# A change to a kernel

A Trainium2 kernel in raw Bass. Each change is traced through the code before it is run; then its result is given, and at the end why.

## The inputs

From the reference program:

~~~python
D_MODEL = 1024
BATCH = 1
SEQ = 256
DEPTH = 1
N_META = 16
CONV_WIDTH = 3
D_CONV = D_MODEL
CONV_GROUPS = 16
SB_HEAD_DIM = 64
SB_HEADS = 16
D_ATTN = SB_HEADS * SB_HEAD_DIM
N_BRANCH = 2
D_IN = 3 * D_CONV + 3 * D_ATTN + N_BRANCH * D_MODEL
D_FF = 2816
Q_BLOCK = 128
RMS_EPS = 1e-6
DEPTH_2 = 2
SSD_WIDTH = D_MODEL
SSD_HEAD_DIM = 64
SSD_HEADS = SSD_WIDTH // SSD_HEAD_DIM
SSD_GROUPS = 2
SSD_HEADS_PER_GROUP = SSD_HEADS // SSD_GROUPS
SSD_STATE = 64
SSD_CONV = 4
SSD_CHUNK = 128
SSD_CONV_DIM = SSD_WIDTH + 2 * SSD_GROUPS * SSD_STATE
GLA_HEADS = 8
GLA_VALUE_WIDTH = D_MODEL
GLA_KEY_WIDTH = D_MODEL // 2
GLA_HEAD_K = GLA_KEY_WIDTH // GLA_HEADS
GLA_HEAD_V = GLA_VALUE_WIDTH // GLA_HEADS
GLA_GATE_RANK = 16
GLA_GATE_NORMALIZER = 16.0
GLA_CHUNK = 64
EVEN_SPLITS = (SSD_WIDTH, SSD_CONV_DIM, SSD_HEADS, GLA_KEY_WIDTH, GLA_KEY_WIDTH, GLA_VALUE_WIDTH, GLA_GATE_RANK, GLA_VALUE_WIDTH)
EVEN_IN_WIDTH = sum(EVEN_SPLITS)
MOBA_HEADS = 16
MOBA_HEAD_DIM = 64
def setup_inputs(seed=0):
    out = dict(first_inputs(seed))
    for name, value in second_inputs(seed + 1).items():
        if name != "x":
            out[name + "_2"] = value
    return out
def setup_inputs(seed=0):
    import zlib
    import numpy as np
    out = dict(_drawn_inputs(seed))
    spreads = {}
    factors = {'b_gate': 7.532,
     'even_norm_2': 3.858,
     'even_conv_b_2': 6.131,
     'even_ssd_norm_2': 7.505,
     'even_gate_b_2': 5.795,
     'even_gla_norm_2': 8.0,
     'odd_norm_2': 8.0,
     'final_norm_2': 20.306,
     'even_d_skip_2': 22.345}
    for name, (base, spread) in spreads.items():
        noise = np.random.default_rng([zlib.crc32(name.encode()), seed]).standard_normal(out[name].shape)
        drawn = base * np.exp(spread * noise) if base else spread * noise
        out[name] = jnp.asarray(drawn.astype(out[name].dtype))
    for name, factor in factors.items():
        out[name] = (out[name] * factor).astype(out[name].dtype)
    return out
~~~

## The kernel

This version passes the check below. Parts that the changes do not touch are left out, as marked.

~~~python
from contextlib import ExitStack
import numpy as np
import concourse.bass as bass
from concourse import mybir
F32 = mybir.dt.float32
F32R = mybir.dt.float32r
I32 = mybir.dt.int32
ALU = mybir.AluOpType
ACT = mybir.ActivationFunctionType
AX_X = mybir.AxisListType.X
P = 128
D = 1024
KT = D // P
META = 16
L = 256
T = META + L
TA = META - 2
TC = TA - 2
NA = T - TA
FF = 2816
FT = FF // P
HEADS = 16
EPS = 1e-6
E_Z, E_XS, E_B, E_C, E_DT, E_Q, E_K, E_V, E_LR, E_G = 0, 1024, 2048, 2176, 2304, 2320, 2832, 3344, 4368, 4384
LR_ROW = 32
SEG = ((0, 0, TA), (NA, 128, 128), (NA + T - 128, 256, 256))
ZC = NA + (T - 128) + (T - 256)
CC = 256 + 128
# ... lines 29 to 88 left out
BPC = 8
CW = BPC * P
STREAM = tiles_of_stream()
FIRST_BLOCK, FIRST_OUT = {}, {}
# ... lines 93 to 102 left out
PARAMS = {}
NPARAM = 0
# ... lines 105 to 108 left out
    PARAMS[_name] = NPARAM
    NPARAM += _n
RAW = 4
RING = 4
V_BANKS = {("v", 0): (0, 1, 2), ("v", 1): (3, 4, 5)}
BANK_OF, EARLIER = [], []
# ... lines 115 to 120 left out
def build(nc, xT, params, weights, masks, gate_w2, out, scratch):
    with ExitStack() as ctx:
# ... lines 123 to 125 left out
        def S(name):
            if name not in sems:
                sems[name] = ctx.enter_context(nc.semaphore(name))
            return sems[name]
# ... lines 130 to 138 left out
        prm = sb("params", NPARAM)
        msk = sb("masks", MASK_COLS)
        gw2 = sb("gate_w2", 512)
        rinv = sb("rinv", T)
        rpost = sb("rinv_post", T)
        rcol = sb("rinv_by_token", 4)
        arena = sb("arena", ARENA)
        acol = sb("decay_rate", 2)
        scans = sb("dt_and_cumsum", 256)
        ps = ctx.enter_context(nc.psum_tensor("ps", [P, 8, 512], F32))
        def v3(ap, n):
            return ap.rearrange("p (a b) -> p a b", a=n)
        xhi, xlo, H = v3(xhi_t[:], KT), v3(xlo_t[:], KT), v3(h_t[:], KT)
# ... lines 152 to 156 left out
        def mask(name):
            o, n = MASKS[name]
            return msk[:, o:o + n]
        def pcol(name, i=0):
            c = PARAMS[name] + i
            return prm[:, c:c + 1]
        class Area:
            def __init__(self, at=0):
                self.at = at
            def __call__(self, *shape):
                n = int(np.prod(shape))
                ap = arena[:, self.at:self.at + n]
                self.at += n
                assert self.at <= ARENA, self.at
                if len(shape) == 2:
                    ap = ap.rearrange("p (a b) -> p a b", a=shape[0])
                if len(shape) == 3:
                    ap = ap.rearrange("p (a b c) -> p a b c", a=shape[0], b=shape[1])
                return ap
# ... lines 176 to 193 left out
        A4 = Area(KT * T)
        fu = A4(2, NA)
        fcv = A4(2, L)
        fgl = A4(2, L)
        fy = A4(2, L)
        A5 = Area()
# ... lines 200 to 206 stand in the diff
        th = A5(2, L)
# ... lines 208 to 238 stand in the diff
        mqp = A9(2, L)
        mzs = A9(4, L)
        mz = A9(2, L)
# ... lines 242 to 244 left out
        mo = A9(2, L)
        SSB = 7
        def bank(n):
            return ps[:, n, :]
# ... lines 249 to 252 left out
            def sig(self, ins, name, k=1):
                ins.then_inc(S(name), k)
                self.n[name] = self.n.get(name, 0) + k
                self.last = (name, self.n[name])
                return ins
            def step(self, ins):
                return self.sig(ins, self.own)
            def settle(self):
                if self.last:
                    self.eng.wait_ge(S(self.last[0]), self.last[1])
        def need(eng, name, n):
            if n > 0:
                eng.wait_ge(S(name), n)
        freed = {}
        parts = 0
        for s_, i_, b_, n_ in STREAM:
# ... lines 269 to 282 left out
                    if f <= c * BPC + BPC - 1 < f + BLOCKS_OF[tile]]
        taken = {}
        cnt = {}
# ... lines 286 to 292 stand in the diff
                cnt[name] = cnt.get(name, 0) + 1
                taken[FIRST_OUT[s_, i_] + o] = (name, cnt[name])
        HALF = {t: n for n, t in enumerate((s_, i_) for s_, i_, b_, n_ in STREAM if s_ in ("eb", "ec", "ex", "ez", "eg"))}
        CONVS = [t for t in HALF if t[0] in ("eb", "ec", "ex")]
# ... lines 297 to 299 left out
        def _(sp_):
# ... lines 301 to 309 left out
            for i in OUT_ORDER[0::2]:
                sp_.wait_ge(S("final"), OUT_ORDER.index(i) + 1)
# ... lines 312 to 314 left out
        def _(pool):
# ... lines 316 to 331 left out
            for i in range(FT):
# ... lines 333 to 335 left out
                      "gelu_scaled")
                pool.wait_ge(S("ffn_hi"), i + 1)
# ... lines 338 to 360 stand in the diff
                pool.wait_ge(S("out_taken"), K_TAKEN[p])
                need(pool, "gla_o", p - 1)
# ... lines 363 to 366 left out
                for e in range(2):
                    rows = slice(64 * e, 64 * e + 64)
                    g.settle()
                    g.step(nc.gpsimd.tensor_tensor(qg[rows, k, e, :], eg[rows, k, :], e_q[rows, k, :], ALU.mult))
# ... lines 371 to 380 stand in the diff
        def _(act):
            a = Steps(act, "act_step")
# ... lines 383 to 386 left out
            act.dma_start(prm[:], params).then_inc(S("load_params"), 16)
# ... lines 388 to 399 left out
            def feed(tile):
                for _ in chunk_of(tile):
                    split_hi()
            def x_high_of(kt, gain, t0, base):
                if base is not None:
                    act.wait_ge(S("h_ready"), base + kt + 1)
# ... lines 406 to 412 left out
            def inverse_rms(dst, width, total, nth, src=None, cols=None):
                act.wait_ge(S("sums_ready"), nth)
# ... lines 415 to 419 left out
            one = mask("one")
# ... lines 421 to 423 left out
            act.dma_start(gw2[:], gate_w2).then_inc(S("load_gate"), 16)
# ... lines 425 to 434 left out
            def softplus_part(p):
# ... lines 436 to 439 left out
                for e in range(2):
                    act.wait_ge(S("act_step"), a.n["act_step"] - 1)
                    a.step(A(sp[:, e, :], sp[:, e, :], ACT.Exp, scale=-1.0))
                for e in range(2):
                    act.wait_ge(S("act_step"), a.n["act_step"] - 1 + e)
# ... lines 445 to 482 left out
            def out_squares(stage, n0, t0):
# ... lines 484 to 490 left out
                act.wait_ge(S("out_ready"), FIRST_OUT[stage, KT - 1] + 1)
# ... lines 492 to 509 left out
            out_squares("fd", KT, META)
            inverse_rms(rpost[:, META:T], L, D, 4)
# ... lines 512 to 581 stand in the diff
            def gla_rms(p):
                act.wait_ge(S("gla_sums"), p + 1)
# ... lines 584 to 587 left out
                a.sig(A(orv, orv, ACT.Exp, scale=-0.5), "gla_rms")
            def gla_high(p):
# ... lines 590 to 624 stand in the diff
            feed(("eo1", 0))
            inverse_rms(rpost[:, 0:L], L, D, 6)
# ... lines 627 to 640 left out
            def soft_exp(j):
                for h in (2 * j, 2 * j + 1):
                    act.wait_ge(S("m_max"), h + 1)
                    q, s_ = h % 4, mst[:, h % 4, :]
# ... lines 645 to 656 left out
            for i in range(KT + 1):
# ... lines 658 to 665 left out
                if i >= MZ_LAG:
                    j = i - MZ_LAG
                    feed(("mz", j))
                    act.wait_ge(S("mz_half"), j + 1)
# ... lines 670 to 673 left out
            for i in range(KT):
                act.wait_ge(S("h_ready"), 3 * KT + i + 1)
# ... lines 676 to 680 left out
            for i in OUT_ORDER[1::2]:
                act.wait_ge(S("final"), OUT_ORDER.index(i) + 1)
# ... lines 683 to 685 left out
        def _(dve):
            d = Steps(dve, "dve_step")
            V = nc.vector
            nxt = [0]
            TT, STT, TS = V.tensor_tensor, V.scalar_tensor_tensor, V.tensor_scalar
# ... lines 691 to 699 left out
            def feed(tile):
                for _ in chunk_of(tile):
                    split_lo()
            def result(tile, o=0, width=NA):
                n = FIRST_OUT[tile] + o
                dve.wait_ge(S("out_ready"), n + 1)
                return bank(BANK_OF[n])[:, 0:width]
# ... lines 707 to 719 left out
            dve.wait_ge(S("rms_ready"), 1)
# ... lines 721 to 724 left out
            dve.wait_ge(S("rinv_T"), 1)
# ... lines 726 to 729 left out
            dve.wait_ge(S("zeroed"), 2)
# ... lines 731 to 846 left out
            def post_norm(nth, gain_post, gain_pre, base, t0):
                dve.wait_ge(S("rms_ready"), nth)
# ... lines 849 to 867 left out
            dve.wait_ge(S("rms_ready"), 3)
            for i in range(FT):
# ... lines 870 to 883 left out
                need(dve, "ffn_split", i - 1)
                d.sig(TT(fy[:, i % 2, :], r, fgl[:, i % 2, :], ALU.mult), "ffn_y")
# ... lines 886 to 927 stand in the diff
            d.step(TS(small2[0:16, :], scans[0:16, :], acol[0:16, 1:2], None, ALU.mult))
            d.settle()
            d.sig(V.tensor_tensor_scan(acs[0:16, :], mask("ones")[0:16, 0:L], small2[0:16, :], 0.0, ALU.mult, ALU.add),
# ... lines 931 to 957 stand in the diff
            def z_half(tile, dst):
                r = result(tile, 0, L)
# ... lines 960 to 962 left out
            def ssd_args(u):
                dve.wait_ge(S("xT_ready"), u + 1)
                d.settle()
# ... lines 966 to 978 stand in the diff
                          op0=ALU.mult, op1=ALU.add), "ssd_y")
            def gate_y(u):
# ... lines 981 to 986 left out
            def gla_args(p):
                need(dve, "sc_ready", p - 1)
                k = p % 2
                gv = gcs[:, p, :].rearrange("p (c t) -> p c t", t=64)
                d.step(TT(ka[:, k, :].rearrange("p (c t) -> p c t", t=64), gv,
                          gv[:, :, 32:33].to_broadcast([P, 4, 64]), ALU.subtract))
                d.sig(TT(kb[:, k, :].rearrange("p (c t) -> p c t", t=64), gv[:, :, 63:64].to_broadcast([P, 4, 64]),
                         gv, ALU.subtract), "gla_arg")
# ... lines 995 to 999 left out
            def gla_states(p):
                dve.wait_ge(S("kv_ready"), p + 1)
# ... lines 1002 to 1008 left out
            def gla_norm(p):
                dve.wait_ge(S("gla_rms"), p + 1)
                for hh in range(2):
                    w_ = slice(L * hh, L * hh + L)
# ... lines 1013 to 1019 left out
            def gla_low(p):
                for h in (2 * p, 2 * p + 1):
# ... lines 1022 to 1064 stand in the diff
                    z_full(("ex", u + 2), xs[:, u + 2, :], name="xsilu")
                z_half(("eg", u + 1), gs[:, (u + 1) % 4, :])
                ssd_y(u + 1)
                z_full(("ez", u + 1), zs[:, 1, :])
# ... lines 1069 to 1074 stand in the diff
            gla_states(3)
            def residual(stage, then):
                for i in range(KT):
# ... lines 1078 to 1085 left out
            dve.wait_ge(S("rms_ready"), 6)
# ... lines 1087 to 1099 left out
            dve.wait_ge(S("rms_ready"), 7)
# ... lines 1101 to 1105 left out
            dve.wait_ge(S("rinv_T"), 3)
# ... lines 1107 to 1117 left out
            def scores_max(j):
                dve.wait_ge(S("s_ready"), j + 1)
                for h in (2 * j, 2 * j + 1):
                    s_, t_ = pr[:, h % 4, :], mst[:, h % 4, :]
                    b_ = bank(4 + 2 * (j % 2) + h % 2)
                    for t in range(2):
                        w_ = slice(0, P) if t == 0 else slice(P, CC)
                        ins = V.tensor_tensor_reduce(out=s_[:, w_], in0=b_[:, w_], in1=mask("causal_neg")[:, w_],
                                                     scale=-1.0, scalar=3.0e38, op0=ALU.add, op1=ALU.min,
                                                     accum_out=t_[:, t:t + 1])
                        d.sig(ins, "m_max") if t else d.step(ins)
            def normalise(j):
# ... lines 1130 to 1134 left out
                for h in (2 * j, 2 * j + 1):
                    s_, t_ = pr[:, h % 4, :], mst[:, h % 4, :]
                    for t in range(2):
                        w_ = slice(0, P) if t == 0 else slice(P, CC)
# ... lines 1139 to 1175 left out
            dve.wait_ge(S("rms_ready"), 8)
# ... lines 1177 to 1183 left out
        def _(pe):
# ... lines 1185 to 1191 left out
            def project(tile, hi, lo, a, b, ready=None, toks=None):
                f, nb, no = FIRST_BLOCK[tile], BLOCKS_OF[tile], FIRST_OUT[tile]
                for o in range(OUTS_OF[tile]):
                    bank_free(no + o)
                step = 1 if toks is None else nb // KT
                for j in range(0, nb, step):
                    c, kt = (f + j) // BPC, j // step
                    at = (c % RING) * CW + ((f + j) % BPC) * P
                    if (f + j) % BPC == 0 or j == 0:
                        pe.wait_ge(S("lo_ready"), c + 1)
                    if ready is not None:
                        ready(kt)
                    first, last = j == 0, j + step >= nb
                    outs = [None] if toks is None else toks
                    for o, tok in enumerate(outs):
                        for n, (w_, x_) in enumerate(((whi, hi), (whi, lo), (wlo, hi))):
                            wt = w_[:, at:at + step * P]
                            s0, s1 = first and n == 0, last and n == 2
                            if tok is None:
                                ins = mm(bank(BANK_OF[no])[:, 0:b - a], wt, x_[:, kt, a:b], start=s0, stop=s1)
                            else:
                                t0, t1 = tok
                                ins = mm(bank(BANK_OF[no + o])[0:t1 - t0, 0:step * P], x_[:, kt, t0:t1], wt,
                                         start=s0, stop=s1)
                        if last:
                            ins.then_inc(S("out_ready"), 1)
                    if (f + j + step) % BPC == 0 and not last:
                        ins.then_inc(S("chunk_read"), 1)
# ... lines 1220 to 1238 left out
            def sums(base, a, b, nth):
# ... lines 1240 to 1242 left out
                ins.then_inc(S("sums_ready"), 1)
            def x_ready(base):
                return lambda kt: pe.wait_ge(S("x_split"), base + kt + 1)
            def rinv_by_token(starts, nth):
                pe.wait_ge(S("rms_ready"), nth)
# ... lines 1248 to 1257 left out
            rinv_by_token(toks3, 1).then_inc(S("rinv_T"), 1)
            for i in range(2):
                project(("v", i), xhi, xlo, 0, T, toks=toks3)
            def scores(p):
                pe.wait_ge(S("out_taken"), Q_TAKEN[p])
# ... lines 1263 to 1269 left out
            def survive(h):
# ... lines 1271 to 1276 left out
                at = (4 + h % 2) * 512 + 256 - TA
# ... lines 1278 to 1281 left out
            def attend(p):
                pe.wait_ge(S("a_ready"), 2 * p + 2)
                need(pe, "att_split", p - 1)
                for n, (c0, k0, t0) in enumerate(SEG):
                    for e in range(2):
                        rows = slice(64 * e, 64 * e + 64)
# ... lines 1288 to 1292 left out
            pe.wait_ge(S("zeroed"), 2)
# ... lines 1294 to 1325 left out
            def out_sums(nth, base, t0):
# ... lines 1327 to 1329 left out
                mm(bank(SSB)[:, 0:T - t0], ones, sq[:, KT - 1, t0:T], start=False, stop=True).then_inc(
# ... lines 1331 to 1342 left out
                project(("fd", i), fhi, flo, 0, L,
                        (lambda kt: pe.wait_ge(S("ffn_split"), kt + 1)) if i == 0 else None)
# ... lines 1345 to 1361 stand in the diff
            for t in range(2):
# ... lines 1363 to 1370 stand in the diff
                             start=t == 0, stop=t == 1, skip_group_check=True)
                ins.then_inc(S("cb_ready"), 1)
            def turn_x(u):
                pe.wait_ge(S("xsilu"), 2 + u + 1)
                need(pe, "ssd_y", u)
                for t in range(2):
                    ins = tr(bank(5)[:, P * t:P * t + P], xs[:, u, P * t:P * t + P], ident)
                ins.then_inc(S("xT_ready"), 1)
            def ssd_heads(u):
                pe.wait_ge(S("xd_ready"), u + 1)
                for h in (2 * u, 2 * u + 1):
                    pe.wait_ge(S("m_ready"), h + 1)
                    rows = slice(64 * (h % 2), 64 * (h % 2) + 64)
                    for t in range(2):
# ... lines 1385 to 1394 stand in the diff
                for t in range(2):
                    ins = tr(bank(6)[:, P * t:P * t + P], kb[:, p % 2, P * t:P * t + P], ident)
                ins.then_inc(S("klT_ready"), 1)
            def gla_scores(p):
                pe.wait_ge(S("gla_qk"), p + 1)
                pe.wait_ge(S("klt_ready"), p + 1)
                for t in range(2):
                    ins = mm(bank(6)[:, L * t:L * t + L], ka[:, p % 2, P * t:P * t + P],
                             qe[:, p % 2, :, P * t:P * t + P], start=True, stop=True)
# ... lines 1404 to 1409 stand in the diff
                    for e in range(2):
                        ins = mm(bank((6, 4)[n % 2])[64 * e:64 * e + 64, P * n:P * n + P],
                                 klt[rows, p % 2, n // 2, 64 * e:64 * e + 64], vb[rows, p % 2, n // 2, P * e:P * e + P],
                                 start=True, stop=True, skip_group_check=True)
                ins.then_inc(S("kv_ready"), 1)
            def gla_out(p):
# ... lines 1416 to 1423 left out
                             start=False, stop=n == 3, skip_group_check=True)
                ins.then_inc(S("gla_o"), 1)
# ... lines 1426 to 1457 stand in the diff
                    project(("ex", u + 3), xhi, xlo, META, T)
            gla_kv(3)
            def ssd_out(i):
# ... lines 1461 to 1467 stand in the diff
            for i in range(2, KT):
                ssd_out(i)
# ... lines 1470 to 1476 left out
            rinv_by_token(toksL, 7).then_inc(S("rinv_T"), 1)
# ... lines 1478 to 1481 left out
            def m_scores(j):
                pe.wait_ge(S("out_taken"), MQ[j])
                need(pe, "mo_ready", j - 1)
                for t in range(2):
                    for e in range(2):
                        rows = slice(64 * e, 64 * e + 64)
# ... lines 1488 to 1497 left out
            def m_attend(j):
                pe.wait_ge(S("p_taken"), 2 * j + 2)
                b_ = bank(4 + 2 * (j % 2))
                for t, (c0, c1) in enumerate(((0, L), (L, CC))):
                    for e in range(2):
                        h, rows = 2 * j + e, slice(64 * e, 64 * e + 64)
# ... lines 1504 to 1535 left out
ARENA = 17600
# ... lines 1537 to 1577 left out
    prm = np.zeros((P, NPARAM), np.float32)
# ... lines 1579 to 1597 left out
    scratch = nc.dram_tensor("decay_rows", (HEADS, L), F32).ap()
# ... lines 1599 to 1602 left out
~~~

## The check

Each version is built for the chip and then run in the instruction-level simulator with its race detector on. The run must end, and the outputs must be finite and agree with the reference within bounds. A version can fail by a data race, a semaphore race, a deadlock, NaN or inf, wrong values, a read of memory that it has not written, or a refusal by the build. The simulator fills memory that was never written with NaN and refuses most reads of bytes that still belong to an earlier tile.

## Change 1, to the kernel above

~~~diff
--- before.py
+++ after.py
@@ -200,7 +200,7 @@
         xs = A5(KT, L)
         gcs = A5(4, L)
         cb = A5(2, CC)
-        tkc = A5(2, P)
+        tkc = v3(scans[:], 2)
         e_q = A5(2, L)
         e_k = A5(2, L)
         vb = A5(2, 2, L)
@@ -208,31 +208,36 @@
         zs = A5(2, L)
         gs = A5(4, L)
         xd = A5(2, P)
-        dec = A5(2, CC)
-        bc = A5(2, 2, L)
+        dec = A5(4, CC)
+        bc = A5(2, L)
         sqy = A5(2, L)
         scr2 = A5(2, L + 4)
-        A7 = Area(A5.at)
+        sqacc = rpost[:, 0:L]
+        A10 = Area(A5.at)
+        qe = A10(2, 2, L)
+        qg = A10(2, 2, L)
+        sc = A10(2, L)
+        A7 = Area(A10.at)
         bT = A7(L)
         cT = A7(2, L)
-        sm = A7(L)
         small1 = A7(L)
         small2 = A7(L)
         acs = A7(L)
-        gtmp = A7(2, L)
         cvo = A7(L)
-        A10 = Area(A5.at)
         ka = A10(2, L)
         kb = A10(2, L)
         eg = A10(2, L)
         em = A10(L)
-        qe = A10(2, 2, L)
-        qg = A10(2, 2, L)
-        klt = A10(2, 2, P)
-        st = A10(3, P)
-        sc = A10(2, L)
+        assert A7.at == A10.at
+        assert A5.at > A4.at and A7.at <= ARENA - KT * T + 4 * L
+        sm = A7(L)
+        gtmp = A7(2, L)
+        grel = A7(2, L)
         osq = A10(512)
         orv = A10(512)
+        st = A10(3, P)
+        assert A7.at <= A10.at
+        klt = A10(2, 2, P)
         A9 = Area()
         mkT = A9(KT, L)
         mval = A9(2, D)
@@ -286,7 +291,8 @@
         for s_, i_, b_, n_ in STREAM:
             name = {"gc": "gate_raw", "ga": "gate_raw", "pc": "conv_merged", "pa": "att_merged", "wo": "mout_ready",
                     "fd": "mout_ready", "fu": "u_ready", "fg": "ffn_y", "es": "small_ready", "ez": "z_half",
-                    "eg": "z_half", "eo1": "eo1_taken", "eo2": "h_ready", "mo": "h_ready", "mz": "mz_half"}.get(s_, "out_taken")
+                    "eg": "z_half", "ev": "v_taken", "eb": "conv_in",
+                    "ec": "conv_in", "ex": "conv_in", "eo1": "eo1_taken", "eo2": "h_ready", "mo": "h_ready", "mz": "mz_half"}.get(s_, "out_taken")
             for o in range(n_):
                 if name == "h_ready" and s_ == "eo2" and i_ == 0:
                     cnt[name] = 2 * KT
@@ -338,23 +344,24 @@
                 g.settle()
                 g.sig(nc.gpsimd.tensor_tensor(flo[:, i, :], fy[:, i % 2, :], fhi[:, i, :].bitcast(F32),
                                               ALU.subtract), "ffn_split")
+            for buf in (cT, scr2[:, :, 0:3], scans[:], qe, qg, sc):
+                g.sig(nc.gpsimd.memset(buf, 0.0), "zeroed")
             add_squares(3 * KT, META)
             add_normed(KT, META)
-            pool.wait_ge(S("rms_ready"), 5)
-            g.sig(nc.gpsimd.memset(cT, 0.0), "zeroed")
-            g.sig(nc.gpsimd.memset(scr2[:, :, 0:3], 0.0), "zeroed")
-            g.sig(nc.gpsimd.memset(scans[:], 0.0), "zeroed")
-            pool.wait_ge(S("cb_taken"), 2)
-            pool.wait_ge(S("xsilu"), 2)
-            pool.wait_ge(S("bc_out"), 16)
-            for buf in (qe, qg, sc):
-                g.sig(nc.gpsimd.memset(buf, 0.0), "zeroed")
+            def gate_sum(i):
+                pool.wait_ge(S("gate_ln"), i + 1)
+                g.settle()
+                g.sig(nc.gpsimd.tensor_tensor(gtmp, gtmp, grel, ALU.add), "gate_sp")
             def ssd_weights(u):
                 for h in (2 * u, 2 * u + 1):
                     pool.wait_ge(S("decay_exp"), h + 1)
                     g.settle()
-                    g.sig(nc.gpsimd.tensor_tensor(dec[:, h % 2, :], dec[:, h % 2, :], cb[:, h // 8, :], ALU.mult),
+                    g.sig(nc.gpsimd.tensor_tensor(dec[:, h % 4, :], dec[:, h % 4, :], cb[:, h // 8, :], ALU.mult),
                           "m_ready")
+            def ssd_add(u):
+                pool.wait_ge(S("sqy_ready"), u + 1)
+                g.settle()
+                g.sig(nc.gpsimd.tensor_tensor(sqacc, sqacc, sqy[:, u % 2, :], ALU.add), "sum_part")
             def gla_products(p):
                 k = p % 2
                 pool.wait_ge(S("gla_exp"), p + 1)
@@ -371,10 +378,19 @@
                     g.settle()
                     ins = nc.gpsimd.tensor_tensor(qe[rows, k, e, :], em[rows], e_q[rows, k, :], ALU.mult)
                     g.sig(ins, "gla_qk") if e else g.step(ins)
+            gate_sum(0)
+            pool.wait_ge(S("cb_taken"), 2)
             for p in range(4):
                 ssd_weights(2 * p)
                 gla_products(p)
+                if p == 0:
+                    gate_sum(1)
+                else:
+                    ssd_add(2 * p - 1)
                 ssd_weights(2 * p + 1)
+                if p:
+                    ssd_add(2 * p)
+            ssd_add(KT - 1)
             add_squares(5 * KT, META)
             add_squares(6 * KT, META)
         @block.scalar
@@ -512,70 +528,106 @@
             split_hi()
             x_high("even_norm", META, KT)
             inverse_rms(rinv[:, META:T], L, D, 5)
-            feed(("es", 0))
-            act.wait_ge(S("small_ready"), 1)
-            a.step(A(small1[0:16, :], sm[0:16, :], ACT.Abs, bias=pcol("dt_bias")[0:16]))
-            a.step(A(acol[0:16, 0:1], pcol("a_log")[0:16], ACT.Exp))
-            a.settle()
-            a.step(A(small1[0:16, :], small1[0:16, :], ACT.Exp, scale=-1.0))
-            a.settle()
-            a.sig(A(small1[0:16, :], small1[0:16, :], ACT.Ln, bias=one[0:16]), "dt_ln")
-            def gate_log(i):
-                act.wait_ge(S("lowrank"), i + 1)
-                need(act, "decay_sum", i - 1)
+            def tap(tile, ct, dst):
+                n = CONVS.index(tile)
+                act.wait_ge(S("conv_in"), n + 1)
+                a.sig(A(dst, scr2[:, n % 2, 0:L], ACT.Identity, scale=pcol("even_conv", ct),
+                        bias=pcol("even_conv_b", ct)), "conv_tap")
+            def gate_logs(n):
+                act.wait_ge(S("lowrank"), n + 1)
+                act.wait_ge(S("gate_negated"), 1)
+                need(act, "decay_sum", 2 * n)
+                for k in range(2):
+                    b_ = bank(4)[:, L * k:L * k + L]
+                    a.step(A(gtmp[:, k, :], b_, ACT.Abs, bias=pcol("gate_b", 2 * n + k), scale=-1.0))
+                for k in range(2):
+                    b_ = bank(4)[:, L * k:L * k + L]
+                    a.step(A(grel[:, k, :], b_, ACT.Relu, bias=pcol("gate_b", 2 * n + k), scale=-1.0))
+                act.wait_ge(S("act_step"), a.n["act_step"] - 2)
+                a.step(A(gtmp, gtmp, ACT.Exp, scale=-1.0))
                 a.settle()
-                b_ = bank(4 + i % 2)[:, 0:L]
-                a.step(A(gtmp[:, i % 2, :], b_, ACT.Abs, bias=pcol("gate_b", i)))
-                a.settle()
-                a.step(A(gtmp[:, i % 2, :], gtmp[:, i % 2, :], ACT.Exp, scale=-1.0))
-                a.settle()
-                a.sig(A(gtmp[:, i % 2, :], gtmp[:, i % 2, :], ACT.Ln, bias=one), "gate_ln")
-            feed(("eb", 0))
-            gate_log(0)
-            gate_log(1)
-            feed(("ec", 0))
-            gate_log(2)
-            gate_log(3)
-            act.wait_ge(S("acs_ready"), 1)
-            act.dma_start(scratch, acs[0:16, :]).then_inc(S("bc_out"), 16)
-            def spread(u):
-                act.dma_start(bc[:, u % 2], scratch[2 * u:2 * u + 2, :].rearrange("(o h) t -> o h t", o=1)
-                              .partition_broadcast(P)).then_inc(S(f"spread{u % 2}"), 16)
+                a.sig(A(gtmp, gtmp, ACT.Ln, bias=one), "gate_ln")
             def half_tanh(tile, src):
                 if tile in CONVS:
                     act.wait_ge(S("xconv"), CONVS.index(tile) + 1)
                 else:
                     act.wait_ge(S("z_half"), taken[FIRST_OUT[tile]][1])
                 a.sig(A(th[:, HALF[tile] % 2, :], src, ACT.Tanh), "z_tanh")
+            def spread(u):
+                act.dma_start(bc, scratch[2 * u:2 * u + 2, :].rearrange("(o h) t -> o h t", o=1)
+                              .partition_broadcast(P)).then_inc(S("spread"), 16)
+            feed(("es", 0))
+            feed(("eb", 0))
+            act.wait_ge(S("small_ready"), 1)
+            a.step(A(small1[0:16, :], sm[0:16, :], ACT.Abs, bias=pcol("dt_bias")[0:16]))
+            a.step(A(small2[0:16, :], sm[0:16, :], ACT.Relu, bias=pcol("dt_bias")[0:16]))
+            a.step(A(acol[0:16, 0:1], pcol("a_log")[0:16], ACT.Exp))
+            act.wait_ge(S("act_step"), a.n["act_step"] - 2)
+            a.step(A(small1[0:16, :], small1[0:16, :], ACT.Exp, scale=-1.0))
+            a.settle()
+            a.sig(A(small1[0:16, :], small1[0:16, :], ACT.Ln, bias=one[0:16]), "dt_ln")
+            feed(("ec", 0))
+            tap(("eb", 0), 8, bT)
+            gate_logs(0)
+            act.wait_ge(S("acs_ready"), 1)
+            act.dma_start(scratch, acs[0:16, :]).then_inc(S("bc_out"), 16)
+            feed(("ex", 0))
+            tap(("ec", 0), 9, cvo)
             half_tanh(("eb", 0), bT)
+            feed(("ex", 1))
+            tap(("ex", 0), 0, xs[:, 0, :])
             half_tanh(("ec", 0), cvo)
-            for i in (0, 1):
-                feed(("ex", i))
-                half_tanh(("ex", i), xs[:, i, :])
             act.wait_ge(S("bc_out"), 16)
             spread(0)
-            spread(1)
-            def decay_exps(u):
+            feed(("eq", 0))
+            tap(("ex", 1), 1, xs[:, 1, :])
+            half_tanh(("ex", 0), xs[:, 0, :])
+            feed(("ek", 0))
+            act.wait_ge(S("rinv_T"), 2)
+            a.step(A(rcol[:, 0:1], bank(6)[:, 0:1], ACT.Copy))
+            a.step(A(rcol[:, 1:2], bank(6)[:, P:P + 1], ACT.Copy))
+            a.sig(A(tkc, bank(6)[:, 256:512].rearrange("p (a b) -> p a b", a=2), ACT.Copy), "tkc_ready")
+            a.settle()
+            half_tanh(("ex", 1), xs[:, 1, :])
+            def decays(u):
+                act.wait_ge(S("spread"), 16 * (u + 1))
+                need(act, "y_ready", u - 1)
                 for h in (2 * u, 2 * u + 1):
-                    act.wait_ge(S("decay_arg"), h + 1)
-                    a.sig(A(dec[:, h % 2, :], dec[:, h % 2, :], ACT.Exp), "decay_exp")
-                if u + 2 < KT:
-                    spread(u + 2)
+                    for t in range(2):
+                        w_ = slice(0, L) if t == 0 else slice(L, CC)
+                        a.step(A(dec[:, h % 4, w_], bc[:, h % 2, P * t:L], ACT.Relu,
+                                 bias=tkc[:, t, LR_ROW + h:LR_ROW + h + 1], scale=-1.0))
+                done = a.n["act_step"]
+                for n, h in enumerate((2 * u, 2 * u + 1)):
+                    act.wait_ge(S("act_step"), done - 2 + 2 * n)
+                    a.sig(A(dec[:, h % 4, :], dec[:, h % 4, :], ACT.Exp, scale=-1.0), "decay_exp")
+                if u + 1 < KT:
+                    spread(u + 1)
+            def take_values(p):
+                need(act, "gla_o", p - 1)
+                for o in range(2):
+                    n = FIRST_OUT["ev", p] + o
+                    act.wait_ge(S("out_ready"), n + 1)
+                    a.sig(A(vb[:, p % 2, o, :], bank(BANK_OF[n])[:, 0:L], ACT.Copy, scale=rcol[:, o:o + 1]), "v_taken")
+            def take_keys(p):
+                act.wait_ge(S("klT_ready"), p + 1)
+                need(act, "kv_ready", p - 1)
+                a.sig(A(klt[:, p % 2].rearrange("p a b -> p (a b)"), bank(6)[:, 0:L], ACT.Copy), "klt_ready")
             def ssd_high(u):
                 act.wait_ge(S("yz_ready"), u + 1)
-                need(act, "sum_part", u - 1)
+                need(act, "sum_part", u - 2)
                 a.sig(A(ehi[:, u, :], xs[:, u, :], ACT.Copy, scale=pcol("ssd_norm", u)), "ye_hi")
-                a.sig(A(sqy[:, u % 2, :], xs[:, u, :], ACT.Square), "sqy_ready")
+                a.sig(A(sqy[:, u % 2, :] if u else sqacc, xs[:, u, :], ACT.Square), "sqy_ready")
             def gla_exps(p):
                 k = p % 2
                 act.wait_ge(S("gla_arg"), p + 1)
                 need(act, "gla_qk", p)
                 need(act, "st_ready", p - 1)
-                a.step(A(em, ka[:, k, :], ACT.Exp, scale=1.0 / 16))
-                a.step(A(kb[:, k, :], kb[:, k, :], ACT.Exp, scale=1.0 / 16))
+                a.step(A(em, ka[:, k, :], ACT.Exp, scale=-1.0 / 16))
+                a.step(A(kb[:, k, :], kb[:, k, :], ACT.Exp, scale=-1.0 / 16))
                 a.settle()
-                a.step(A(ka[:, k, :], ka[:, k, :], ACT.Exp, scale=-1.0 / 16))
-                a.sig(A(eg[:, k, :], gcs[:, p, :], ACT.Exp, scale=1.0 / 16), "gla_exp")
+                a.step(A(ka[:, k, :], ka[:, k, :], ACT.Exp, scale=1.0 / 16))
+                a.sig(A(eg[:, k, :], gcs[:, p, :], ACT.Exp, scale=-1.0 / 16), "gla_exp")
             def gla_squares(p):
                 act.wait_ge(S("gla_o"), p + 1)
                 a.sig(A(osq, bank(6), ACT.Square), "gla_sq")
@@ -590,35 +642,43 @@
                 for h in (2 * p, 2 * p + 1):
                     act.wait_ge(S("gla_og"), h + 1)
                     a.sig(A(ehi[:, KT + h, :], gs[:, h % 4, :], ACT.Copy), "go_hi")
+            decays(0)
             for p in range(4):
                 u = 2 * p
-                feed(("eq", p))
-                decay_exps(u)
-                feed(("ek", p))
                 if p:
+                    feed(("eq", p))
+                    feed(("ek", p))
                     gla_squares(p - 1)
                 gla_exps(p)
                 feed(("ev", p))
+                take_values(p)
                 if p:
                     gla_rms(p - 1)
                 feed(("ez", u))
                 half_tanh(("ez", u), zs[:, 0, :])
-                decay_exps(u + 1)
+                decays(u + 1)
                 feed(("eg", u))
                 half_tanh(("eg", u), gs[:, u % 4, :])
                 if p:
                     gla_high(p - 1)
+                else:
+                    gate_logs(1)
+                take_keys(p)
                 ssd_high(u)
                 if p < 3:
                     feed(("ex", u + 2))
+                    tap(("ex", u + 2), u + 2, xs[:, u + 2, :])
                     half_tanh(("ex", u + 2), xs[:, u + 2, :])
                 feed(("ez", u + 1))
                 half_tanh(("ez", u + 1), zs[:, 1, :])
+                if p < 3:
+                    decays(u + 2)
                 feed(("eg", u + 1))
                 half_tanh(("eg", u + 1), gs[:, (u + 1) % 4, :])
                 ssd_high(u + 1)
                 if p < 3:
                     feed(("ex", u + 3))
+                    tap(("ex", u + 3), u + 3, xs[:, u + 3, :])
                     half_tanh(("ex", u + 3), xs[:, u + 3, :])
             gla_squares(3)
             exp_and_ln()
@@ -886,42 +946,46 @@
                 feed(("fg", i))
             out_tiles("fd", META, 3 * KT)
             post_norm(4, "g_post_ffn", "even_norm", 2 * KT, META)
+            halves = prm[:, PARAMS["even_conv"]:PARAMS["even_conv"] + 50]
+            d.step(TS(halves, halves, 0.5, None, ALU.mult))
+            gate_b = prm[:, PARAMS["gate_b"]:PARAMS["gate_b"] + 4]
+            d.sig(TS(gate_b, gate_b, -1.0, None, ALU.mult), "gate_negated")
+            dve.wait_ge(S("zeroed"), 8)
             dve.wait_ge(S("rms_ready"), 5)
             rL = rinv[:, META:T]
-            dve.wait_ge(S("zeroed"), 5)
             r = result(("es", 0), 0, L)
             d.sig(TT(sm, r, rL, ALU.mult), "small_ready")
             feed(("es", 0))
-            def convolve(tile, ct, dst):
+            def conv_in(tile):
                 r = result(tile, 0, L)
-                s_ = scr2[:, CONVS.index(tile) % 2, :]
-                d.settle()
-                d.sig(TT(s_[:, 3:3 + L], r, rL, ALU.mult), "out_taken")
-                feed(tile)
-                d.settle()
-                d.step(TS(dst, s_[:, 0:L], pcol("even_conv", ct), pcol("even_conv_b", ct), ALU.mult, ALU.add))
+                d.settle()
+                d.sig(TT(scr2[:, CONVS.index(tile) % 2, 3:3 + L], r, rL, ALU.mult), "conv_in")
+            def conv_rest(tile, ct, dst):
+                n = CONVS.index(tile)
+                dve.wait_ge(S("conv_tap"), n + 1)
                 for j in (1, 2, 3):
                     d.settle()
-                    ins = STT(out=dst, in0=s_[:, j:L + j], scalar=pcol("even_conv", 10 * j + ct), in1=dst,
+                    ins = STT(out=dst, in0=scr2[:, n % 2, j:L + j], scalar=pcol("even_conv", 10 * j + ct), in1=dst,
                               op0=ALU.mult, op1=ALU.add)
                     d.sig(ins, "xconv") if j == 3 else d.step(ins)
+            def convolve(tile, ct, dst):
+                conv_in(tile)
+                feed(tile)
+                conv_rest(tile, ct, dst)
             def z_full(tile, dst, src=None, name="dve_step", rows=slice(0, P)):
                 src = dst if src is None else src
                 n = HALF[tile]
                 dve.wait_ge(S("z_tanh"), n + 1)
                 d.sig(STT(out=dst, in0=th[rows, n % 2, :], scalar=1.0, in1=src, op0=ALU.add, op1=ALU.mult), name)
-            def decay_sum(i):
-                dve.wait_ge(S("gate_ln"), i + 1)
-                d.settle()
-                d.step(TS(small2, bank(4 + i % 2)[:, 0:L], pcol("gate_b", i), 0.0, ALU.add, ALU.min))
-                d.settle()
-                d.step(TT(small2, small2, gtmp[:, i % 2, :], ALU.subtract))
-                d.settle()
-                d.sig(V.tensor_tensor_scan(gcs[:, i, :], mask("restart"), small2, 0.0, ALU.mult, ALU.add), "decay_sum")
-            d.settle()
-            d.step(TS(small2[0:16, :], sm[0:16, :], pcol("dt_bias")[0:16], 0.0, ALU.add, ALU.max))
+            def decay_sums(n):
+                dve.wait_ge(S("gate_sp"), n + 1)
+                for k in range(2):
+                    d.sig(V.tensor_tensor_scan(gcs[:, 2 * n + k, :], mask("restart"), gtmp[:, k, :], 0.0, ALU.mult,
+                                               ALU.add), "decay_sum")
+            conv_in(("eb", 0))
+            feed(("eb", 0))
+            conv_in(("ec", 0))
             dve.wait_ge(S("dt_ln"), 1)
-            d.settle()
             d.step(TT(scans[0:16, :], small2[0:16, :], small1[0:16, :], ALU.add))
             d.step(TS(acol[0:16, 1:2], acol[0:16, 0:1], -1.0, None, ALU.mult))
             d.settle()
@@ -931,27 +995,33 @@
                   "acs_ready")
             d.settle()
             d.sig(V.tensor_copy(scans[LR_ROW:LR_ROW + 16, :], acs[0:16, :]), "scans_ready")
-            halves = prm[:, PARAMS["even_conv"]:PARAMS["even_conv"] + 50]
-            d.step(TS(halves, halves, 0.5, None, ALU.mult))
-            convolve(("eb", 0), 8, bT)
-            decay_sum(0)
-            decay_sum(1)
-            convolve(("ec", 0), 9, cvo)
-            decay_sum(2)
-            decay_sum(3)
+            feed(("ec", 0))
+            conv_rest(("eb", 0), 8, bT)
+            conv_in(("ex", 0))
+            feed(("ex", 0))
+            conv_rest(("ec", 0), 9, cvo)
             z_full(("eb", 0), bT, name="xsilu")
-            convolve(("ex", 0), 0, xs[:, 0, :])
+            conv_in(("ex", 1))
+            feed(("ex", 1))
+            decay_sums(0)
             for g_ in range(2):
                 r = slice(64 * g_, 64 * g_ + 64)
                 z_full(("ec", 0), cT[r, g_, :], cvo[r], "xsilu" if g_ else "dve_step", r)
-            convolve(("ex", 1), 1, xs[:, 1, :])
+            conv_rest(("ex", 0), 0, xs[:, 0, :])
+            def take_queries(p):
+                r = result(("eq", p), 0, L)
+                need(dve, "gla_qk", p - 1)
+                d.sig(STT(out=e_q[:, p % 2, :], in0=r, scalar=0.125, in1=rL, op0=ALU.mult, op1=ALU.mult), "out_taken")
+            def take_keys(p):
+                r = result(("ek", p), 0, L)
+                d.sig(TT(e_k[:, p % 2, :], r, rL, ALU.mult), "out_taken")
+            take_queries(0)
+            feed(("eq", 0))
+            conv_rest(("ex", 1), 1, xs[:, 1, :])
             z_full(("ex", 0), xs[:, 0, :], name="xsilu")
+            take_keys(0)
+            feed(("ek", 0))
             z_full(("ex", 1), xs[:, 1, :], name="xsilu")
-            dve.wait_ge(S("rinv_T"), 2)
-            d.settle()
-            d.step(V.tensor_copy(rcol[:, 0:1], bank(6)[:, 0:1]))
-            d.step(V.tensor_copy(rcol[:, 1:2], bank(6)[:, P:P + 1]))
-            d.sig(V.tensor_copy(tkc, bank(6)[:, 256:512].rearrange("p (a b) -> p a b", a=2)), "tkc_ready")
             for g_ in range(2):
                 dve.wait_ge(S("cb_ready"), g_ + 1)
                 d.sig(TT(cb[:, g_, :], bank(4 + g_)[:, 0:CC], mask("causal"), ALU.mult), "cb_taken")
@@ -966,13 +1036,6 @@
                 dtv = tkc[:, :, 2 * u:2 * u + 2].unsqueeze(3).to_broadcast([P, 2, 2, 64])
                 d.sig(TT(xd.rearrange("p t (h c) -> p t h c", c=64),
                          bank(5)[:, 0:L].rearrange("p (t h c) -> p t h c", t=2, c=64), dtv, ALU.mult), "xd_ready")
-                dve.wait_ge(S(f"spread{u % 2}"), 16 * (u // 2 + 1))
-                for h in (2 * u, 2 * u + 1):
-                    for t in range(2):
-                        w_ = slice(0, L) if t == 0 else slice(L, CC)
-                        ins = TS(dec[:, h % 2, w_], bc[:, u % 2, h % 2, P * t:L],
-                                 tkc[:, t, LR_ROW + h:LR_ROW + h + 1], 0.0, ALU.subtract, ALU.min)
-                        d.sig(ins, "decay_arg") if t else d.step(ins)
             def ssd_y(u):
                 dve.wait_ge(S("y_ready"), u + 1)
                 d.sig(STT(out=xs[:, u, :], in0=xs[:, u, :], scalar=pcol("d_skip", u), in1=bank(5)[:, 0:L],
@@ -1022,43 +1085,39 @@
                     dve.wait_ge(S("go_hi"), h + 1)
                     d.sig(TT(elo[:, KT + h, :], gs[:, h % 4, :], ehi[:, KT + h, :].bitcast(F32), ALU.subtract),
                           "go_split")
+            dve.wait_ge(S("tkc_ready"), 1)
             for p in range(4):
-                u, k = 2 * p, p % 2
-                r = result(("eq", p), 0, L)
-                need(dve, "gla_qk", p - 1)
-                d.sig(STT(out=e_q[:, k, :], in0=r, scalar=0.125, in1=rL, op0=ALU.mult, op1=ALU.mult), "out_taken")
+                u = 2 * p
                 if p:
+                    take_queries(p)
                     gla_states(p - 1)
-                feed(("eq", p))
+                    feed(("eq", p))
+                    z_full(("ex", u + 1), xs[:, u + 1, :], name="xsilu")
+                    ssd_args(u)
+                    take_keys(p)
+                    feed(("ek", p))
+                gla_args(p)
+                feed(("ev", p))
                 if p:
-                    z_full(("ex", u + 1), xs[:, u + 1, :], name="xsilu")
-                ssd_args(u)
-                r = result(("ek", p), 0, L)
-                d.sig(TT(e_k[:, k, :], r, rL, ALU.mult), "out_taken")
-                feed(("ek", p))
-                if p == 0:
-                    dve.wait_ge(S("zeroed"), 8)
-                gla_args(p)
-                need(dve, "gla_o", p - 1)
-                for o in range(2):
-                    r = result(("ev", p), o, L)
-                    d.sig(TS(vb[:, k, o, :], r, rcol[:, o:o + 1], None, ALU.mult), "out_taken")
-                feed(("ev", p))
-                ssd_y(u)
+                    ssd_y(u)
                 z_half(("ez", u), zs[:, 0, :])
                 if p:
                     gla_norm(p - 1)
-                ssd_args(u + 1)
+                    ssd_args(u + 1)
+                else:
+                    ssd_args(0)
                 z_half(("eg", u), gs[:, u % 4, :])
+                if p == 0:
+                    ssd_y(0)
                 z_full(("ez", u), zs[:, 0, :])
                 gate_y(u)
                 z_full(("eg", u), gs[:, u % 4, :])
-                dve.wait_ge(S("klT_ready"), p + 1)
-                d.sig(V.tensor_copy(klt[:, k].rearrange("p a b -> p (a b)"), bank(6)[:, 0:L]), "klt_ready")
                 if p:
                     gla_low(p - 1)
                 if p < 3:
                     convolve(("ex", u + 2), u + 2, xs[:, u + 2, :])
+                if p == 0:
+                    ssd_args(1)
                 z_half(("ez", u + 1), zs[:, 1, :])
                 ssd_low(u)
                 if p < 3:
@@ -1069,6 +1128,8 @@
                 gate_y(u + 1)
                 z_full(("eg", u + 1), gs[:, (u + 1) % 4, :])
                 ssd_low(u + 1)
+                if p == 0:
+                    decay_sums(1)
                 gla_scores(p)
                 if p < 3:
                     convolve(("ex", u + 3), u + 3, xs[:, u + 3, :])
@@ -1345,17 +1406,16 @@
             out_sums(2, 3 * KT, META)
             project_together([("es", 0), ("eb", 0), ("ec", 0)], xhi, xlo, [(META, T)] * 3, x_ready(2 * KT))
             sums(4 * KT, META, T, 5)
-            def low_rank(i):
-                need(pe, "decay_sum", i - 1)
-                mm(bank(4 + i % 2)[:, 0:L], gw2[:, P * i:P * i + P], sm, start=True, stop=True).then_inc(S("lowrank"), 1)
+            def low_ranks(n):
+                for k in range(2):
+                    i = 2 * n + k
+                    ins = mm(bank(4)[:, L * k:L * k + L], gw2[:, P * i:P * i + P], sm, start=True, stop=True)
+                ins.then_inc(S("lowrank"), 1)
             project(("ex", 0), xhi, xlo, META, T)
             pe.wait_ge(S("load_gate"), 16)
             pe.wait_ge(S("small_ready"), 1)
-            low_rank(0)
-            low_rank(1)
+            low_ranks(0)
             project(("ex", 1), xhi, xlo, META, T)
-            low_rank(2)
-            low_rank(3)
             project(("eq", 0), xhi, xlo, META, T)
             rinv_by_token(toksL, 5)
             pe.wait_ge(S("scans_ready"), 1)
@@ -1363,8 +1423,9 @@
                 ins = tr(bank(6)[:, 256 + P * t:256 + P * t + P], scans[:, P * t:P * t + P], ident)
             ins.then_inc(S("rinv_T"), 1)
             project(("ek", 0), xhi, xlo, META, T)
+            project(("ev", 0), xhi, xlo, META, T, toks=toksL)
             pe.wait_ge(S("xsilu"), 2)
-            pe.wait_ge(S("decay_sum"), 4)
+            pe.wait_ge(S("gate_ln"), 1)
             for g_ in range(2):
                 for t in range(2):
                     ins = mm(bank(4 + g_)[:, (0, L)[t]:(L, CC)[t]], bT[:, P * t:P * t + P], cT[:, g_, P * t:L],
@@ -1385,10 +1446,9 @@
                         ins = mm(bank(5)[rows, P * t:L], xd[:, t, rows], dec[:, h % 2, (0, L)[t]:(L, CC)[t]],
                                  start=t == 0, stop=t == 1, skip_group_check=True)
                 ins.then_inc(S("y_ready"), 1)
-            def ssd_squares(u):
-                pe.wait_ge(S("sqy_ready"), u + 1)
-                mm(bank(SSB)[:, 0:L], ones, sqy[:, u % 2, :], start=u == 0, stop=u == KT - 1).then_inc(
-                    S("sum_part") if u < KT - 1 else S("sums_ready"), 1)
+            def ssd_sums():
+                pe.wait_ge(S("sum_part"), KT - 1)
+                mm(bank(SSB)[:, 0:L], ones, sqacc, start=True, stop=True).then_inc(S("sums_ready"), 1)
             def turn_keys(p):
                 pe.wait_ge(S("gla_kl"), p + 1)
                 need(pe, "gla_on", p)
@@ -1404,6 +1464,9 @@
                 ins.then_inc(S("sc_ready"), 1)
             def gla_kv(p):
                 pe.wait_ge(S("sc_taken"), p + 1)
+                pe.wait_ge(S("v_taken"), 2 * p + 2)
+                if p == 0:
+                    pe.wait_ge(S("gate_ln"), 2)
                 need(pe, "gla_rms", p)
                 for n in range(3):
                     rows = slice(64 * (n % 2), 64 * (n % 2) + 64)
@@ -1426,32 +1489,35 @@
             def gla_sums(p):
                 pe.wait_ge(S("gla_sq"), p + 1)
                 mm(bank(4), ones, osq, start=True, stop=True).then_inc(S("gla_sums"), 1)
-            pe.wait_ge(S("cb_taken"), 2)
             pe.wait_ge(S("tkc_ready"), 1)
             for p in range(4):
                 u = 2 * p
                 if p:
                     project(("eq", p), xhi, xlo, META, T)
-                turn_x(u)
-                if p:
-                    ssd_squares(u - 1)
+                    turn_x(u)
                     gla_kv(p - 1)
-                if p:
                     project(("ek", p), xhi, xlo, META, T)
                     gla_out(p - 1)
-                project(("ev", p), xhi, xlo, META, T, toks=toksL)
-                ssd_heads(u)
-                if p:
+                    project(("ev", p), xhi, xlo, META, T, toks=toksL)
+                    ssd_heads(u)
                     gla_sums(p - 1)
                 project(("ez", u), xhi, xlo, META, T)
-                turn_x(u + 1)
+                if p:
+                    turn_x(u + 1)
+                else:
+                    pe.wait_ge(S("cb_taken"), 2)
+                    turn_x(0)
                 project(("eg", u), xhi, xlo, META, T)
+                if p == 0:
+                    ssd_heads(0)
+                    low_ranks(1)
                 turn_keys(p)
                 if p < 3:
                     project(("ex", u + 2), xhi, xlo, META, T)
+                if p == 0:
+                    turn_x(1)
                 project(("ez", u + 1), xhi, xlo, META, T)
                 ssd_heads(u + 1)
-                ssd_squares(u)
                 project(("eg", u + 1), xhi, xlo, META, T)
                 gla_scores(p)
                 if p < 3:
@@ -1461,7 +1527,7 @@
                 project(("eo1", i), ehi, elo, 0, L,
                         (lambda kt: pe.wait_ge(S("ye_split"), kt + 1)) if i == 0 else None)
             ssd_out(0)
-            ssd_squares(KT - 1)
+            ssd_sums()
             gla_out(3)
             ssd_out(1)
             gla_sums(3)
~~~

### Trace

1. Hunks in order.
- Layout: `tkc` becomes a view of `scans`. `dec` goes from 2 to 4 slots of CC and `bc` to one buffer. `sqacc` aliases `rpost[:, 0:L]`. A7 and A10 are repacked and `grel` is new.
- Bank release names: `v_taken` for ev, `conv_in` for eb, ec and ex.
- Pool: six memsets move earlier; `gate_sum` and `ssd_add` are added; `ssd_weights` uses `dec[:, h % 4, :]`.
- ACT: `tap`, `gate_logs`, `decays`, `take_values` and `take_keys` are new, and there is one `spread` semaphore.
- DVE: convolutions are split, `gate_b` is negated, `decay_sums` uses `gate_sp`, and the decay arguments, `vb` and `klt` leave this engine. The order for p = 0 changes.
- PE: `low_ranks` on bank 4, a new order for p = 0, and `ssd_sums` in place of `ssd_squares`. The matmul of `ssd_heads` is a context line.

2. Does the arena fit? A5 holds 2048 + 1024 + 768 + 512 + 512 + 1024 + 512 + 512 + 1024 + 256 + 1536 + 512 + 512 + 520 = 11272 elements. A10 adds qe 1024, qg 1024 and sc 512, giving 13832. A7 then adds bT, cT, small1, small2, acs and cvo (1792), giving 15624. A10 adds ka, kb, eg and em (1792), also 15624, so the equality assert holds. The bound is 17600 - 2176 + 1024 = 16448, and A4 ends at 2176 + 516 + 1536 = 4228. A7 ends at 16904. A10 reaches 17032 after `st` and 17544 after `klt`, under 17600. All asserts pass.

3. Do the early memsets hit live bytes? cT, scr2, qe, qg and sc lie between 10752 and 14344, above the end of A4. The owners of the other hidden areas are left out. The count is 2 earlier increments plus 6, and `dve.wait_ge(S("zeroed"), 8)` matches it.

4. `tkc` over `scans`: the ACT copy runs after `rinv_T` 2, which PE signals on the last transpose reading `scans`. The DVE writes precede `scans_ready`, which PE waited for. The view is safe.

5. `gtmp`: `gate_logs(0)` writes it with Abs, Exp and Ln. `gate_ln` 1 releases the Pool add, `gate_sp` releases the scans, and `need(act, "decay_sum", 2 * n)` holds round 1 until 2 scans are done. The Exp waits for `act_step - 2`, which covers both Abs. The Relus into `grel` precede Exp and Ln in ACT's step count, and `a.settle()` before Ln covers them. Signs: -min(x, 0) + ln(1 + e^-|x|) is a positive softplus, so the cumulative sum is negated; `gla_exps` flips all four scales accordingly.

6. Bank 4 for `low_ranks(1)`: PE has passed `cb_taken` 2 before `turn_x(0)`, and `gate_ln` 1 before the cb matmuls. `gla_kv(0)` waits for `gate_ln` 2 before it writes banks 6 and 4. No conflict is left there.

7. `bc` with one buffer: `decays(u)` waits for `spread` 16(u + 1). It issues `spread(u + 1)` after its second Exp, whose wait is on `done`, the last Relu that reads `bc`. The write-after-read is closed.

8. `sqacc`: ACT writes the u = 0 square; Pool adds u = 1..7 after `sqy_ready` u + 1, giving 7 `sum_part` increments. `ssd_sums` waits for KT - 1 = 7. Slot reuse at u = 3 needs `sum_part` 1, the add of u = 1 from the same slot. This agrees.

9. Does the p = 0 order close a cycle? ACT `decays(0)` needs `spread` 16 and tkc. Pool `ssd_weights(0)` needs `decay_exp` and `cb_taken`. PE `turn_x(0)` comes after ez 0, DVE `ssd_args(0)` after `z_half(ez 0)`, PE `ssd_heads(0)` after eg 0, then `ssd_y(0)`. `gate_logs(1)` waits for `lowrank` 2, which follows `ssd_heads(0)`. `turn_x(1)` needs `ssd_y` 1. No cycle appears in the printed lines.

10. `dec`: do all users agree on the slot? ACT writes `dec[:, h % 4, w_]` and Pool scales `dec[:, h % 4, :]`. PE in `ssd_heads` still reads `dec[:, h % 2, (0, L)[t]:(L, CC)[t]]`.
- u = 0: heads 0 and 1, written to slots 0 and 1, read from 0 and 1. Equal.
- u = 1: heads 2 and 3, written to slots 2 and 3, read from 0 and 1. PE takes heads 0 and 1.
- u = 3: heads 6 and 7, written to 2 and 3, read from 0 and 1.
- u = 7: heads 14 and 15, again read from 0 and 1.
So y of every odd u is computed with another pair's decay.

11. Does something order that stray read against the next write of slots 0 and 1? The next writer is ACT `decays(2)`, placed in p = 0 after `half_tanh(("ez", 1), ...)`. Its waits are `spread` 48 and `need(act, "y_ready", u - 1)`, that is `y_ready` >= 1. That value comes from `ssd_heads(0)`; `ssd_heads(1)` signals 2. The preceding ACT wait is `z_half` for ez 1, whose DVE instruction needs nothing of PE later than the projection of ez 1, and PE issues that before `ssd_heads(1)`. DVE's `ssd_y(1)`, the consumer of `y_ready` 2, comes after `z_half(("ez", 1))`, and ACT's wait does not cover it. In the other direction, `ssd_heads(1)` waits for `xd_ready` 2 and `m_ready` 3 and 4, which concern heads 2 and 3 and precede `decays(2)`. Hence the PE read of `dec` slots 0 and 1 and the ACT Relu writes for heads 4 and 5 have no edge either way. The Trainium skill states that engines are independent and meet only through semaphores. The wait `u - 1` suits four slots and leaves this two-slot read uncovered.

12. Does the pattern repeat? `decays(4)` needs `y_ready` 3, from u = 2, while `ssd_heads(3)` reads slots 0 and 1 and signals 4. It is the same gap.

13. Weighing: the slot mismatch is certain and makes odd pairs wrong on every schedule. The unordered pair is also fixed by the semaphores, is met inside p = 0, and comes before any output comparison. The race detector should therefore stop on `dec`, with wrong values as the second candidate if it does not. The forecast is a data race between PE `ssd_heads(1)` and ACT `decays(2)`.

Verdict before the run: it fails with a data race (chance of passing: 2 in 100).

### Result

The version failed with a data race.

~~~text
RaceCondition: Single-core race (core 0)
WRITE(arena) without proper synchronization with prior op READ(arena) which is PE instruction #4158, but this WRITE is only synchronized with PE instructions through #4157.
Prior Instruction I-9778 :  PE Matmult wait:S[m_ready]>=3 out=[dt.float32@ps_set+2560:[[4096, 64], [1, 256]]] in=[dt.float32@arena_set+8192:[[17600, 128], [1, 256]], dt.float32@arena_set+7936:[[17600, 128], [1, 64]]] start_tensor_calc=True stop_tensor_calc=False tile_size=(128, 64) tile_position=(0, 0) 
Current Instruction I-2212 : ACT Activation wait:S[y_ready]>=1 out=[dt.float32@arena_set+8192:[[17600, 128], [1, 256]]] in=[dt.float32@arena_set+9728:[[17600, 128], [1, 256]], dt.float32@dt_and_cumsum_set+36:[[256, 128], [1, 1]], -1, 0] func=ActivationFunctionType.Relu  update:S[act_step]++1
~~~

## Trying a fix

Steps 10 and 11 found this fault. The read at `arena_set+8192` is PE's slot 0 of `dec`, taken under `m_ready` 3, so by head 2. The current instruction is ACT's Relu for head 4 (bias at column 36), waiting on `y_ready` 1. PE must read slot `h % 4`.

~~~diff
--- before.py
+++ after.py
@@ -1444,5 +1444,5 @@
                     rows = slice(64 * (h % 2), 64 * (h % 2) + 64)
                     for t in range(2):
-                        ins = mm(bank(5)[rows, P * t:L], xd[:, t, rows], dec[:, h % 2, (0, L)[t]:(L, CC)[t]],
+                        ins = mm(bank(5)[rows, P * t:L], xd[:, t, rows], dec[:, h % 4, (0, L)[t]:(L, CC)[t]],
                                  start=t == 0, stop=t == 1, skip_group_check=True)
                 ins.then_inc(S("y_ready"), 1)
~~~

With `h % 4` in all three users, `ssd_heads(1)` reads slots 2 and 3, and `decays(2)` reuses slots 0 and 1 only after `y_ready` 1, which their last reader signals. Every later pair repeats this, and odd pairs get their own decay. No count or space changes. The remaining risk is a second fault hidden behind the early stop, likely in the repacked area or the new order for p = 0. Chance of passing: 86 in 100.

The patched version passed the check.

The pass confirms the cause: with `h % 4` at the read in `ssd_heads`, the detector finds no race and the outputs agree with the reference. The patch cures the fault, adds no wait and gives up no part of the change. The hidden second fault that the forecast allowed for did not appear in the simulator; the patched version was not run on a chip. Returning every user to two slots would also need a stricter wait in `decays`, and would take back part of the change.

## Why change 1 failed

The rule, from the code: every user of one head's data must address the same slot, and the wait before a slot is rewritten must cover the last reader of that slot. Before the change every user had `h % 2`, and `ssd_args(u + 1)` wrote `dec` on DVE after `ssd_y(u)`, whose wait for `y_ready` u + 1 protected both slots. A chip would be harmed (not run): even in perfect order odd pairs are multiplied by another pair's decay.

The trace in hindsight. The forecast was right, and steps 10 and 11 decided it. Step 3 is false in "lie between 10752 and 14344": `bT` starts at 13832, so `cT` runs from 14088 to 14600; the conclusion about A4's end at 4228 is unaffected. Step 11 is false in saying that `m_ready` 3 and 4 "precede `decays(2)`": Pool raises them after the Exps of `decays(1)`, and nothing orders those increments against `decays(2)`. They do not wait for it, so the missing edge stands. Step 3 also rested on left-out lines for other owners of the bytes of the early memsets. The patched version's pass settles the deadlock doubt of step 9 and the memset doubt of step 3 for the simulator only. The wrong values named second come from the same line, so the patched version is free of them.

To carry over. When a change alters the number of slots of a rotating buffer or the writer's wait, check the slot index at every writer and reader on every engine, unchanged lines included, and match the wait to the last reader of the reused slot.
